# A change to a kernel

A Trainium2 kernel in Tile. Each change is traced through the code before it is run; then its result is given, and at the end why.

## The inputs

From the reference program:

~~~python
D_MODEL = 1024
BATCH = 1
SEQ = 256
DEPTH = 2
MLA_HEADS = 8
QK_NOPE = 64
QK_ROPE = 32
V_HEAD = 64
Q_LORA = 256
KV_LORA = 256
ROPE_THETA = 10000.0
ATTN_BLOCK = 128
SC_GROUPS = 8
SC_WIDTH = 512
SC_K = 3
CF_GROUPS = 8
CF_WIDTH = 512
CF_K = 31
GM_GROUPS = 4
GM_WIDTH = 512
GM_CHUNK = 128
N_BRANCH = 4
FFN_HIDDEN = -(-8 * D_MODEL // (3 * 256)) * 256
N_IN = Q_LORA + KV_LORA + QK_ROPE + 3 * SC_WIDTH + 2 * CF_WIDTH + 2 * GM_WIDTH + N_BRANCH * D_MODEL
EPS = 1e-6
kernel_name = "hybrid_gated_parallel_encoder"
_drawn_inputs = setup_inputs
def setup_inputs(seed: int = 0) -> dict:
    key = jax.random.key(seed)
    ks = iter(jax.random.split(key, 40))
    def nrm(shape, scale):
        return jax.random.normal(next(ks), shape, jnp.float32) * scale
    def gain(shape):
        return 1.0 + nrm(shape, 0.05)
    L, D = DEPTH, D_MODEL
    x = jax.random.normal(next(ks), (BATCH, SEQ, D), jnp.float32)
    offs = jax.random.randint(next(ks), (BATCH, 1), 0, SEQ, dtype=jnp.int32)
    positions = jnp.arange(SEQ, dtype=jnp.int32)[None, :] + offs
    return {
        "x": x,
        "positions": positions,
        "norm_mix_pre": gain((L, D)),
        "w_in": nrm((L, D, N_IN), D ** -0.5),
        "mla_q_norm": gain((L, Q_LORA)),
        "w_uq": nrm((L, Q_LORA, MLA_HEADS * (QK_NOPE + QK_ROPE)), Q_LORA ** -0.5),
        "mla_kv_norm": gain((L, KV_LORA)),
        "w_ukv": nrm((L, KV_LORA, MLA_HEADS * (QK_NOPE + V_HEAD)), KV_LORA ** -0.5),
        "w_o_mla": nrm((L, MLA_HEADS * V_HEAD, D), (MLA_HEADS * V_HEAD) ** -0.5),
        "sc_conv_w": nrm((L, SC_K, SC_WIDTH), SC_K ** -0.5),
        "w_o_sc": nrm((L, SC_WIDTH, D), SC_WIDTH ** -0.5),
        "cf_conv_w": nrm((L, CF_K, CF_WIDTH), CF_K ** -0.5),
        "cf_conv_b": nrm((L, CF_WIDTH), 0.02),
        "cf_ln_g": gain((L, CF_WIDTH)),
        "cf_ln_b": nrm((L, CF_WIDTH), 0.02),
        "w_o_cf": nrm((L, CF_WIDTH, D), CF_WIDTH ** -0.5),
        "gm_ln_g": gain((L, GM_WIDTH)),
        "gm_ln_b": nrm((L, GM_WIDTH), 0.02),
        "gm_ws": nrm((L, GM_GROUPS, GM_CHUNK, GM_CHUNK), GM_CHUNK ** -0.5),
        "gm_bs": 1.0 + nrm((L, GM_GROUPS, GM_CHUNK), 0.02),
        "w_o_gm": nrm((L, GM_WIDTH, D), GM_WIDTH ** -0.5),
        "gate_b": nrm((L, N_BRANCH, D), 0.02),
        "w_out": nrm((L, D, D), D ** -0.5),
        "norm_mix_post": gain((L, D)),
        "norm_ffn_pre": gain((L, D)),
        "w_ffn_in": nrm((L, D, 2 * FFN_HIDDEN), D ** -0.5),
        "w_ffn_out": nrm((L, FFN_HIDDEN, D), FFN_HIDDEN ** -0.5),
        "norm_ffn_post": gain((L, D)),
    }
def setup_inputs(seed=0):
    import zlib
    import numpy as np
    out = dict(_drawn_inputs(seed))
    spreads = {}
    factors = {'mla_q_norm': 8.0,
     'mla_kv_norm': 7.617,
     'cf_conv_b': 3.09,
     'cf_ln_b': 5.963,
     'gm_ln_b': 5.527,
     'gm_bs': 5.712,
     'gate_b': 5.902,
     'cf_ln_g': 3.222,
     'gm_ln_g': 3.612}
    for name, (base, spread) in spreads.items():
        noise = np.random.default_rng([zlib.crc32(name.encode()), seed]).standard_normal(out[name].shape)
        drawn = base * np.exp(spread * noise) if base else spread * noise
        out[name] = __import__('jax').numpy.asarray(drawn.astype(out[name].dtype))
    for name, factor in factors.items():
        out[name] = (out[name] * factor).astype(out[name].dtype)
    return out
~~~

## The kernel

This version passes the check below. Parts that the changes do not touch are left out, as marked.

~~~python
import math
from contextlib import ExitStack
import numpy as np
import concourse.bass as bass
import concourse.tile as tile
from concourse import mybir
from concourse.masks import make_identity
from concourse._compat import with_exitstack
F32 = mybir.dt.float32
F32R = mybir.dt.float32r
I32 = mybir.dt.int32
AF = mybir.ActivationFunctionType
ALU = mybir.AluOpType
AX = mybir.AxisListType
P = 128
L = 2
D = 1024
S = 256
T = S // P
KD = D // P
H = 8
DN = 64
DR = 32
DQ = DN + DR
CFK = 31
CPAD = CFK // 2
FH = 2816
EPS = 1e-6
NCOL = 148
KG = L * NCOL
UW = 2048
ROOM = 64
LEADS = (0, 6, 9, 12, 21)
FIRST = 544
O_CQ, O_CKV, O_KR = 0, 256, 512
O_SCB, O_SCC, O_SCX = 544, 1056, 1568
O_CFA, O_CFG, O_GMU, O_GMV, O_GATE = 2080, 2592, 3104, 3616, 4128
BRANCHES = (("sc", 1), ("gm", 3), ("mla", 0), ("cf", 2))
def unit_list():
    u = []
    def add(src, r0, r1, cols):
        u.append((src, r0, r1, cols))
    kr = (list(range(0, 256)) + list(range(512, 528)) + list(range(256, 512)) + list(range(528, 544)))
    for r0, r1 in ((0, 384), (384, 768), (768, 1024)):
        add("w_in", r0, r1, kr)
    for r0 in (0, 512):
        add("w_in", r0, r0 + 512, slice(O_GMV, O_GMV + 512))
    for j in range(2):
        for o in (O_CFG, O_CFA):
            add("w_in", 0, D, slice(o + 256 * j, o + 256 * (j + 1)))
    for j in range(2):
        add("w_in", 0, D, slice(O_GMU + 256 * j, O_GMU + 256 * (j + 1)))
    add("w_uq", 0, 256, slice(0, 768))
    add("w_ukv", 0, 256, slice(0, 1024))
    for j in range(2):
        for o in (O_SCC, O_SCX):
            add("w_in", 0, D, slice(o + 256 * j, o + 256 * (j + 1)))
    for j in range(2):
        add("w_in", 0, D, slice(O_SCB + 256 * j, O_SCB + 256 * (j + 1)))
    for b, gi in BRANCHES:
        for n in range(2):
            o = O_GATE + gi * D + 512 * n
            for r0 in (0, 512):
                add("w_in", r0, r0 + 512, slice(o, o + 512))
            add("w_o_" + b, 0, 512, slice(512 * n, 512 * (n + 1)))
    for n in range(2):
        for r0 in (0, 512):
            add("w_out", r0, r0 + 512, slice(512 * n, 512 * (n + 1)))
    for o in (0, FH):
        for r0 in (0, 512):
            add("w_ffn_in", r0, r0 + 512, slice(o, o + 512))
    for j in range(2, FH // 256):
        for o in (0, FH):
# ... lines 74 to 77 left out
def unit_width(u):
    _, r0, r1, cols = u
    n = len(cols) if isinstance(cols, list) else cols.stop - cols.start
    return (r1 - r0) // P * n
@with_exitstack
def hybrid_encoder(ctx: ExitStack, tc: tile.TileContext, wts, x_in, pos, invf, cols, rows, wst, out):
    nc = tc.nc
    clock = [0.7]
    at = {"ACT": 0.7, "DVE": 0.7, "POOL": 0.7, "SP": 0.7}
    dma = [1.5]
    done, last, touch = {}, {}, {}
    def mark(d, r, t):
        k = d.setdefault(r[0], {})
        k[r[1:]] = max(k.get(r[1:], 0.0), t)
    def when(d, r):
        return max([t for (lo, hi), t in d.get(r[0], {}).items() if lo < r[2] and r[1] < hi], default=0.0)
    pending = {e: [] for e in at}
    seq = [0]
    nested = [0]
    opened = {}
    def isap(v):
        return hasattr(v, "tensor") and hasattr(v, "shape")
    def width(a):
        n = 1
        for d in a.shape[1:]:
            n *= d
        return n
    def region(a):
        r = a.ap[1:]
        lo = a.offset
        return a.name, lo, lo + sum(abs(st) * (n - 1) for st, n in r) + 1
    def cost_act(op, outs, ins):
        return width(outs[0]) / 1200.0 + 0.195 + 0.05 * (len(ins) > 1) + 0.19 * (len(outs) > 1)
    def cost_dve(op, outs, ins):
        sb = all(a.space == bass.MemoryType.SB for a in ins)
        n = max(width(a) for a in (*outs, *ins[:1]))
        if op in ("tensor_copy", "tensor_scalar") and sb:
            n /= 2
        return n / 960.0 + 0.16 + 0.05 * (op == "scalar_tensor_tensor")
    def cost_pool(op, outs, ins):
        return 0.57 if op == "tensor_tensor" else 0.28
    class Op:
        def ready(self):
            return max([self.since] + [when(done, v) for v in self.ins] + [when(last, v) for v in self.outs])
        def order(self):
            return (self.rank() if callable(self.rank) else self.rank), self.n
    def clashes(outs, ins):
        found = []
        for regs, writes in ((outs, True), (ins, False)):
            for n, lo, hi in regs:
                for p in touch.get(n, ()):
                    if any(m == n and a < hi and lo < b for m, a, b in (p.outs + p.ins if writes else p.outs)):
                        found.append(p)
        return found
    class Engine:
        def __init__(self, eng, key, cost):
            self.eng, self.key, self.cost = eng, key, cost
        def __getattr__(self, op):
            f = getattr(self.eng, op)
            def run(*a, **k):
                rank, then, after = k.pop("rank", 1), k.pop("then", None), k.pop("after", [])
                aps = [v for v in (*a, *k.values()) if isap(v)]
                outs = [k.get("out", aps[0])] + [k[n] for n in ("accum_out",) if n in k]
                ins = [v for v in aps if not any(v is o for o in outs)]
                o = Op()
                seq[0] += 1
                o.n, o.key, o.rank, o.then, o.left, o.since = seq[0], self.key, rank, then, True, clock[0]
                o.cost = self.cost(op, outs, ins)
                o.emit = lambda: f(*a, **k)
# ... lines 147 to 153 left out
    def issue(o):
# ... lines 155 to 159 left out
        at[e] = t = max(at[e], o.ready()) + o.cost
# ... lines 161 to 164 left out
        o.emit()
        if o.then:
            o.then(t)
    def event(until):
        best = None
        for e, ops in pending.items():
            if not ops or at[e] > until:
                continue
            free = [(max(o.ready(), at[e]), o) for o in ops if not any(d.left for d in o.deps)]
            if not free:
                continue
            t = min(f[0] for f in free)
            if t <= until and (best is None or t < best[0]):
                best = t, min((o for f, o in free if f <= t + 0.01), key=Op.order)
        if best is None:
            return False
        issue(best[1])
        return True
    def pump(until):
        while event(until):
            pass
    def urge(ops):
        for o in ops:
            if o.left and o.rank != -1:
                o.rank = -1
                urge(o.deps)
    def flush(ops):
        if any(o.left for o in ops):
            urge(ops)
            t = clock[0]
            while any(o.left for o in ops):
                t += 0.1
                pump(t)
    class Tensor:
        def step(self, out, ins, us):
            regs, to = [region(v) for v in ins], region(out)
            flush(clashes([to], regs))
# ... lines 202 to 214 left out
        def matmul(self, out, lhsT, rhs, **k):
            n = width(out)
            self.step(out, (lhsT, rhs), n / 2400.0 + 0.0133 if rhs.dtype == F32R else n / 600.0 + 0.006 if n > 64 else 0.14)
            nc.tensor.matmul(out, lhsT, rhs, **k)
        def transpose(self, out, in_, identity):
            self.step(out, (in_,), 0.109 if clock[0] > 9.0 else 0.171)
            nc.tensor.transpose(out=out, in_=in_, identity=identity)
    act, dve, pool, sp, pe = Engine(nc.scalar, "ACT", cost_act), Engine(nc.vector, "DVE", cost_dve), Engine(nc.gpsimd, "POOL", cost_pool), Engine(nc.sync, "SP", lambda *a: 0.1), Tensor()
    cp = ctx.enter_context(tc.tile_pool(name="cp", bufs=1))
    wp = ctx.enter_context(tc.tile_pool(name="wp", bufs=1))
    sb = ctx.enter_context(tc.tile_pool(name="sb", bufs=1))
    ps = ctx.enter_context(tc.tile_pool(name="ps", bufs=1, space=bass.MemoryType.PSUM))
    B_RAW, B_HI, B_SLOT, B_BIG, B_GAIN = 4, 5, 25, 2, 2
    WARM = 16
    STEP = 7.0
    NEAR = 0
    FAST = -0.5
    cnt = [0]
    def nm(s):
        cnt[0] += 1
        return f"{s}_{cnt[0]}"
    def slot(dt=F32, s="s"):
        return sb.tile([P, 512], dt, tag="s", name=nm(s), bufs=B_SLOT)
    def big(s="h"):
        return sb.tile([P, D], F32, tag="big", name=nm(s), bufs=B_BIG)
    def small(n, s="c"):
        return sb.tile([P, n], F32, tag=f"c{n}", name=nm(s), bufs=6 if n < 8 else 4)
    rings = {"pb": [], "psd": []}
    held = set()
    def oldest(tag):
        return next(b for b in rings[tag] if b not in held)
    def psum(tag, s, hold):
        b = ps.tile([P, 512], F32, tag=tag, name=nm(s), bufs=4)
        n = b[:, 0:1].name
        if len(rings[tag]) == 4:
            old = oldest(tag)
            rings[tag].remove(old)
            flush(list(touch.get(old, ())))
            opened[n] = max(last.get(old, {}).values(), default=0.0) + 0.05
        rings[tag].append(n)
        if hold:
            held.add(n)
        return b
    def bank(s="pb", hold=False):
        return psum("pb", s, hold)
    def sbank(s="psd", hold=False):
        return psum("psd", s, hold)
    def load(dst, src, after=0.0):
        nc.sync.dma_start(dst, src)
        n = 4.0 * width(dst) * dst.shape[0]
        dma[0] = max(dma[0], clock[0] + 1.0, after + 1.0) + n / 400e3 + 0.15
        mark(done, region(dst), dma[0] + 1.8)
    units = unit_list()
    widths = [unit_width(u) for u in units]
    offs = [0]
    for w in widths:
        offs.append(offs[-1] + w)
    NU = len(units)
    stands = [u for u in range(NU) if units[u][2] - units[u][1] == D]
    leads = {stands[k] for k in LEADS}
    def phase(i):
        u = i % NU
        return (2 if u in leads else 1 if u in stands else 0) * ROOM // 4
    class Weights:
        def __init__(self):
            self.nd = self.ns = self.n = self.nf = 0
            self.raw, self.parts = {}, {}
        def load(self, i, t=0.0):
            l, u = divmod(i, NU)
            w, after = widths[u], t
            t = wp.tile([P, UW], F32, tag="raw", name=nm("raw"), bufs=B_RAW)
            o = (l * offs[-1] + offs[u]) * P
            src = wts[o : o + w * P].rearrange("(p w) -> p w", w=w)
            step = FIRST if i == 0 else w
            for c in range(0, w, step):
                load(t[:, c : c + step], src[:, c : c + step], after)
            self.raw[i] = t
        def split(self, i):
            w = widths[i % NU]
            both = wp.tile([P, 2 * UW + ROOM], F32R, tag="hl", name=nm("hl"), bufs=B_HI)
            at0 = phase(i)
            h, lo = both[:, at0 : at0 + UW], both[:, UW + at0 : 2 * UW + at0]
            raw = self.raw.pop(i)
            step = FIRST if i == 0 else 1024
            self.parts[i] = (h, lo)
            spans = [(c, min(w, c + step)) for c in range(0, w, step)]
            def rank():
                return 0 if i <= self.n + NEAR else 3
            for c, e in spans:
                act.copy(h[:, c:e], raw[:, c:e], rank=rank)
                dve.tensor_tensor(lo[:, c:e], raw[:, c:e], h[:, c:e], op=ALU.subtract, rank=rank, then=self.more if e == w else None)
        def more(self, t=0.0):
            if self.nd < L * NU:
                self.load(self.nd, t)
                self.nd += 1
                self.fill()
        def fill(self):
            while self.ns < min(self.nf + B_HI, self.nd):
                self.ns += 1
                self.split(self.ns - 1)
        def use(self, n):
            i = self.n
            self.n += 1
            while i not in self.parts:
                flush(list(pending["DVE"][:1]))
            w = widths[i % NU]
            return tuple(a[:, :w].rearrange("p (k n) -> p k n", n=n) for a in self.parts.pop(i))
        def free(self, n=1):
            self.nf += n
            self.fill()
    W = Weights()
    def split(hi, lo, src, rank=1):
        act.copy(hi, src, rank=rank)
        dve.tensor_tensor(lo, src, hi, op=ALU.subtract, rank=rank)
    def group(o, terms, first=True, last=True):
        n = len(terms)
        for i, (lh, ll, rh, rl) in enumerate(terms):
            pe.matmul(o, lh, rh, start=(first and i == 0), stop=False)
            pe.matmul(o, lh, rl, start=False, stop=False)
            pe.matmul(o, ll, rh, start=False, stop=(last and i == n - 1))
            poll()
    def transposes(o, ins, rows_out=P):
        for j, a in enumerate(ins):
            pe.transpose(out=o[:rows_out, j * P : (j + 1) * P], in_=a, identity=ident)
    mhalf = cp.tile([P, 2], F32, name="mhalf")
    pool.memset(mhalf, -0.5)
    warm = cp.tile([P, 2], F32, name="warm")
    act.activation(warm, mhalf, AF.Gelu_apprx_tanh)
    def rstd_of(r, ms, eps=EPS, rank=1):
        pool.tensor_scalar(r, ms, eps, None, op0=ALU.add, rank=rank)
        pool.tensor_tensor(r, r, mhalf[:, : ms.shape[-1]], op=ALU.pow, rank=rank)
    x = cp.tile([P, T, D], F32, name="x")
    def gain(l, i):
        g = sb.tile([P, D], F32, tag="gain", name=nm("gain"), bufs=B_GAIN)
        load(g, rows[l : l + 1, i * D : (i + 1) * D].partition_broadcast(P))
        return g
    def brow(l, i):
        g = slot(s="brow")
        o = 4 * D + 512 * i
        load(g, rows[l : l + 1, o : o + 512].partition_broadcast(P))
        return g
    def gate_row(l, gi, n):
        g = slot(s="brow")
        o = 4 * D + 4 * 512 + D * gi + 512 * n
        load(g, rows[l : l + 1, o : o + 512].partition_broadcast(P))
        return g
    for c in (slice(0, 512), slice(512, D)):
        load(x[:, 0, c], x_in[0:P, c])
    cos = cp.tile([P, T, 16], F32, name="cos")
    sin = cp.tile([P, T, 16], F32, name="sin")
    g_col = cos[:, 0, :KD]
    nc.scalar.dma_start(g_col, cols[:, KG : KG + KD])
    mark(done, region(g_col), 3.4)
    g_wide = sb.tile([P, D], F32, tag="gain", name="g_wide", bufs=B_GAIN).rearrange("p (k n) -> p k n", n=P)
    for j in range(2):
        k = slice(4 * j, 4 * j + 4)
        dve.tensor_copy(g_wide[:, k, :], g_col[:, k].rearrange("p (k o) -> p k o", o=1).broadcast_to([P, 4, P]))
    for _ in range(2):
        W.load(W.nd)
        W.nd += 1
    load(x[:, 1, :], x_in[P : 2 * P, :])
    for _ in range(2):
        W.load(W.nd)
        W.nd += 1
    qk0 = brow(0, 0)
    ident = cp.tile([P, P], F32, name="ident")
    make_identity(nc, ident)
    colt = cp.tile([P, L, NCOL], F32, name="colt")
    hcol = cp.tile([P, L, 124], F32, name="hcol")
    pii = sb.tile([P, T], I32, tag="pii", name="pii")
    fr = small(16, "fr")
    def tables():
        load(colt, cols[:, :KG].rearrange("p (l n) -> p l n", n=NCOL))
        for t in range(T):
            load(pii[:, t : t + 1], pos[0, t * P : (t + 1) * P].rearrange("(p o) -> p o", o=1))
        load(fr, invf)
    def rope_tables():
        pi = small(T, "pi")
        dve.tensor_copy(pi, pii)
        ang = small(T * 16, "ang")
        n = small(T * 16, "n")
        for t in range(T):
            dve.tensor_scalar(ang[:, t * 16 : (t + 1) * 16], fr, pi[:, t : t + 1], None, op0=ALU.mult)
        magic = 12582912.0
        dve.tensor_scalar(n, ang, float(np.float32(1.0 / (2 * math.pi))), None, op0=ALU.mult)
        dve.tensor_scalar(n, n, magic, None, op0=ALU.add)
        dve.tensor_scalar(n, n, magic, None, op0=ALU.subtract)
        c1 = 6.28125
        c2 = math.floor((2 * math.pi - c1) * 2**20) / 2**20
        c3 = 2 * math.pi - c1 - c2
        for c in (c1, c2, c3):
            dve.scalar_tensor_tensor(ang, n, -c, ang, op0=ALU.mult, op1=ALU.add)
        lim = 3.1415925
        dve.tensor_scalar(ang, ang, lim, -lim, op0=ALU.min, op1=ALU.max)
        act.activation(sin.rearrange("p t f -> p (t f)"), ang, AF.Sin)
        dve.scalar_tensor_tensor(n, ang, -1.0, ang, op0=ALU.mult, op1=ALU.max)
        dve.tensor_scalar(n, n, -1.0, math.pi / 2, op0=ALU.mult, op1=ALU.add)
        act.activation(cos.rearrange("p t f -> p (t f)"), n, AF.Sin)
    hth = cp.tile([P, T, KD, P], F32R, name="hth")
    htl = cp.tile([P, T, KD, P], F32R, name="htl")
    def pre_norm(t, g):
# ... lines 416 to 419 left out
        for j in range(2):
            c = slice(512 * j, 512 * (j + 1))
            act.activation(h[:, c], x[:, t, c], AF.Square, scale=D ** -0.5, accum_out=ss[:, j : j + 1], rank=FAST)
            if j == 0:
                pool.tensor_scalar(s1, ss[:, 0:1], EPS, None, op0=ALU.add, rank=FAST)
        rstd_of(r, ss[:, 1:2], s1, rank=FAST)
        if callable(g):
            g = g()
        for j in range(2):
            c = slice(512 * j, 512 * (j + 1))
            dve.scalar_tensor_tensor(h[:, c], x[:, t, c], r, g[j] if isinstance(g, list) else g[:, c], op0=ALU.mult, op1=ALU.mult, rank=FAST)
        def turn():
            for j in range(2):
                yield need(h)
                b = sbank()
                transposes(b, [h[:, 512 * j + P * k : 512 * j + P * (k + 1)] for k in range(4)])
                bv = b.rearrange("p (k n) -> p k n", n=P)
                split(hth[:, t, 4 * j : 4 * j + 4, :], htl[:, t, 4 * j : 4 * j + 4, :], bv, FAST)
        return turn()
    def post_norm(t, banks, g, store=False):
        y = big()
        ss = small(2)
        s1 = small(1)
        r = small(1)
        for j in range(2):
            c = slice(512 * j, 512 * (j + 1))
            sq = slot(s="sq")
            q = act.activation(sq, banks[j], AF.Square, scale=D ** -0.5, accum_out=ss[:, j : j + 1], rank=FAST)
            if j == 0:
                pool.tensor_scalar(s1, ss[:, 0:1], EPS, None, op0=ALU.add, rank=FAST)
            dve.tensor_tensor(y[:, c], banks[j], g[:, c], op=ALU.mult, rank=FAST, after=[q])
        rstd_of(r, ss[:, 1:2], s1, rank=FAST)
        for j in range(2):
            c = slice(512 * j, 512 * (j + 1))
            dve.scalar_tensor_tensor(x[:, t, c], y[:, c], r, x[:, t, c], op0=ALU.mult, op1=ALU.add, rank=FAST)
            if store:
                sp.dma_start(out[t * P : (t + 1) * P, c], x[:, t, c])
    pre = {}
    def ht(t, k):
        return hth[:, t, k, :], htl[:, t, k, :]
    def b_unit():
        wh, wl = W.use(256)
        b = bank()
        for f in range(2):
            c = slice(f * P, (f + 1) * P)
            o = b[:, f * S : (f + 1) * S].rearrange("p (t n) -> p t n", n=P)
            group(o, [(wh[:, k, c], wl[:, k, c], hth[:, :, k, :], htl[:, :, k, :]) for k in range(KD)])
        W.free()
        return b
    waiting = []
    order = [0]
    def need(*aps, after=0.0):
        return clock[0] + after, aps
    def start(g):
        order[0] += 1
        waiting.append([order[0], g, (0.0, ())])
        return g
    def ready(w):
        due, aps = w[2]
        if due > clock[0]:
            return False
        for a in aps:
            if when(done, region(a)) > clock[0] or clashes((), [region(a)]):
                return False
        if len(rings["psd"]) < 4:
            return True
        b = oldest("psd")
        return not touch.get(b) and max(last.get(b, {}).values(), default=0.0) <= clock[0]
    def poll():
        nested[0] += 1
        moved = True
        while moved:
            moved = False
            for w in list(waiting):
                if ready(w):
                    w[2] = next(w[1], None)
                    if w[2] is None:
                        waiting.remove(w)
                    moved = True
                    break
        nested[0] -= 1
    def drain(g):
        nested[0] += 1
        for w in waiting:
            if w[1] is g:
                waiting.remove(w)
                for _ in g:
                    pass
                break
        nested[0] -= 1
    rope_done = []
    def ft2(t):
        return t.rearrange("p (f n) -> p f n", f=2)
    def layer(l):
        cw = hcol[:, l, 0:124].rearrange("p (f k) -> p f k", k=CFK)
        cfb = colt[:, l, 124:128]
        cfg_, cfbb = colt[:, l, 128:132], colt[:, l, 132:136]
        scw = colt[:, l, 136:148].rearrange("p (f k) -> p f k", k=3)
        ops = {}
        qc = [slot(F32R, "cth") for _ in range(2)]
        ql = [slot(F32R, "ctl") for _ in range(2)]
        vn = []
        krs = []
        def mla_pre(t, b0, b1):
            ss = small(2)
            r = small(2)
            cn = slot(s="cn")
            kr = small(DR, "kr")
            for j, b in enumerate((b0, b1)):
                act.activation(cn[:, 256 * j : 256 * (j + 1)], b[:, :256], AF.Square, scale=1.0 / 16, accum_out=ss[:, j : j + 1])
                act.copy(kr[:, 16 * j : 16 * (j + 1)], b[:, 256:272])
            rstd_of(r, ss)
            for j, b in enumerate((b0, b1)):
                c = slice(256 * j, 256 * (j + 1))
                dve.scalar_tensor_tensor(cn[:, c], b[:, :256], r[:, j : j + 1], norm_qk[:, c], op0=ALU.mult, op1=ALU.mult)
            krs.append(kr)
            return cn
        def mla_tr(t, cn):
            yield need(cn)
            b = sbank()
            transposes(b, [cn[:, P * k : P * (k + 1)] for k in range(4)])
            for j in range(2):
                o = slice(t * P, (t + 1) * P)
                split(ft2(qc[j])[:, :, o], ft2(ql[j])[:, :, o], b[:, 256 * j : 256 * (j + 1)].rearrange("p (f n) -> p f n", f=2))
        def layer_stats(src):
            st = small(6, "st")
            mv = small(2, "mv")
            r = small(1)
            dve.bn_stats(st, src)
            dve.bn_aggr(mv, st)
            rstd_of(r, mv[:, 1:2])
            return mv, r
        def gm_pre(t, b):
            gv = slot(s="gv")
            act.activation(gv, b, AF.Gelu_apprx_tanh)
            mv, r = layer_stats(gv)
            dve.scalar_tensor_tensor(gv, gv, mv[:, 0:1], gm[0], op0=ALU.subtract, op1=ALU.mult)
            dve.scalar_tensor_tensor(gv, gv, r, gm[1], op0=ALU.mult, op1=ALU.add)
            vn.append(gv)
        ua, uv = [], []
        norm_qk = brow(l, 0) if l else qk0
        gm = []
        def gm_rows():
            gm.extend(brow(l, i) for i in (1, 2, 3))
            gm.append(slot(s="wst"))
            load(gm[3], wst[l])
        trs = []
        def compressed(t):
            drain(pre[t])
            bs = [bank(), bank()]
            for u in range(3):
                if t == 0:
                    ua.append(W.use(544))
                wh, wl = ua[u]
                ks = range(3 * u, min(KD, 3 * u + 3))
                for p in range(3):
                    for k in ks:
                        a, w = (ht(t, k)[p == 1], (wh, wl)[p == 2])
                        for n in range(2):
                            c = slice(272 * n, 272 * (n + 1))
                            pe.matmul(bs[n][:, :272], a, w[:, k % 3, c], start=(k == 0 and p == 0), stop=(k == KD - 1 and p == 2))
                        poll()
                if t == T - 1:
                    W.free()
            trs.append(start(mla_tr(t, mla_pre(t, *bs))))
        def gated(t):
            b = bank()
            for u in range(2):
                if t == 0:
                    uv.append(W.use(512))
                group(b, [ht(t, 4 * u + k) + (uv[u][0][:, k, :], uv[u][1][:, k, :]) for k in range(4)], u == 0, u == 1)
                if t == T - 1:
                    W.free()
            gm_pre(t, b)
        steps = [(compressed, t) for t in range(T)] + [(gated, t) for t in range(T)]
        if l == 0:
            first()
            for f, t in steps:
                if f is gated and t == 0:
                    gm_rows()
                    tables()
                f(t)
        else:
            gm_rows()
            for f, t in steps[::2] + steps[1::2]:
                f(t)
        if not rope_done:
            dve.tensor_scalar(hcol, colt[:, :, 0:124], 0.5, None, op0=ALU.mult)
            rope_done.append(True)
            rope_tables()
        zc = [slot(s="zc") for _ in range(2)]
        yc = [slot(s="yc") for _ in range(2)]
        for j in range(2):
            b = b_unit()
            th = slot(s="th")
            act.activation(th, b, AF.Tanh, scale=0.5)
            b = b_unit()
            dve.scalar_tensor_tensor(zc[j], th, 1.0, b, op0=ALU.add, op1=ALU.mult)
        def split_op(name, j, src):
            hi, lo = slot(F32R, name + "h"), slot(F32R, name + "l")
            split(hi, lo, src)
            ops[name][j] = (ft2(hi), ft2(lo))
        def cf_gen():
            ops["cf"] = [None, None]
            for j in range(2):
                y = ft2(yc[j])
                for f in range(2):
                    ff = 2 * j + f
                    act.activation(y[:, f, :], ft2(zc[j])[:, f, :], AF.Identity, bias=cfb[:, ff : ff + 1], scale=cw[:, ff, CPAD : CPAD + 1])
            for k in range(CFK):
                if k == CPAD:
                    continue
                a, e = max(0, CPAD - k), min(S, S + CPAD - k)
                for j in range(2):
                    y = ft2(yc[j])
                    for f in range(2):
                        ff = 2 * j + f
                        dve.scalar_tensor_tensor(y[:, f, a:e], ft2(zc[j])[:, f, a + k - CPAD : e + k - CPAD], cw[:, ff, k : k + 1], y[:, f, a:e], op0=ALU.mult, op1=ALU.add, rank=2)
            so = [slot(s="cfo") for _ in range(2)]
            xns = []
            for t in range(T):
# ... lines 641 to 645 left out
                xn = slot(s="xn")
                dve.tensor_scalar(xn, b, mv[:, 0:1], r, op0=ALU.subtract, op1=ALU.mult)
                xns.append(xn)
            for t in range(T):
# ... lines 650 to 653 left out
                for f in range(4):
                    act.activation(ft2(so[f // 2])[:, f % 2, tt], b[:, P * f : P * (f + 1)], AF.Silu, bias=cfbb[:, f : f + 1], scale=cfg_[:, f : f + 1])
            for j in range(2):
                split_op("cf", j, so[j])
        g_cf = start(cf_gen())
        ug = []
        for j in range(2):
            b = b_unit()
            u = slot(s="gu")
            act.activation(u, b, AF.Gelu_apprx_tanh)
            ug.append(u)
        def gm_gen():
            ops["gm"] = [None, None]
            for j in range(2):
                yield need(*vn, gm[3])
# ... lines 669 to 676 left out
                for t in range(T):
                    tt = slice(t * P, (t + 1) * P)
                    dve.tensor_tensor(ft2(y)[:, :, tt], ft2(b)[:, :, tt], bsb, op=ALU.add)
                dve.tensor_tensor(y, y, ug[j], op=ALU.mult)
                split_op("gm", j, y)
        g_gm = start(gm_gen())
# ... lines 683 to 686 left out
        def q3(a):
            return a[:, :384].rearrange("p (h d) -> p h d", d=DQ)
        def rope(dst1, dst2, r1, r2, c, s):
            n = 1
            for d in r1.shape[1:]:
                n *= d
            tmp = slot(s="rt")
            tv = [tmp[:, n * i : n * (i + 1)] for i in range(4)]
            if len(r1.shape) == 3:
                tv = [a.rearrange("p (h d) -> p h d", d=16) for a in tv]
            dve.tensor_tensor(tv[0], r1, c, op=ALU.mult)
            dve.tensor_tensor(tv[1], r2, s, op=ALU.mult)
            dve.tensor_tensor(tv[2], r2, c, op=ALU.mult)
            dve.tensor_tensor(tv[3], r1, s, op=ALU.mult)
            dve.tensor_tensor(dst1, tv[0], tv[1], op=ALU.subtract)
            dve.tensor_tensor(dst2, tv[2], tv[3], op=ALU.add)
        def ct(j, t, k):
            c = slice(t * P, (t + 1) * P)
            return ft2(qc[j])[:, k, c], ft2(ql[j])[:, k, c]
        for t in range(T):
            q = []
            for n in range(2):
                b = bank()
                c = slice(384 * n, 384 * (n + 1))
                group(b[:, :384], [ct(0, t, k) + (uqh[:, k, c], uql[:, k, c]) for k in range(2)])
                qq = slot(s="q")
                act.copy(qq[:, :384], b[:, :384])
                q.append(qq)
            qs.append(q)
        W.free()
        ukh, ukl = W.use(1024)
        for t in range(T):
            ks = [slot(s="k") for _ in range(2)]
            v = slot(s="v")
            for n in range(2):
                b = bank()
                c = slice(512 * n, 512 * (n + 1))
                group(b, [ct(1, t, k) + (ukh[:, k, c], ukl[:, k, c]) for k in range(2)])
                bv = b.rearrange("p (h d) -> p h d", d=2 * DN)
                act.copy(q3(ks[n])[:, :, 0:DN], bv[:, :, 0:DN])
                act.copy(v[:, 256 * n : 256 * (n + 1)].rearrange("p (h d) -> p h d", d=DN), bv[:, :, DN:])
            kss.append(ks)
            vs.append(v)
        W.free()
        def mla_gen():
            ops["mla"] = [None, None]
            scale = DQ ** -0.5
            for t in range(T):
# ... lines 735 to 745 left out
            for hp in range(4):
# ... lines 747 to 749 left out
                s = slot(s="kT")
                act.copy(s[:DQ, :], b[:DQ, :])
                kT.append(s[:DQ, :].rearrange("p (h n) -> p h n", h=2))
            qT = {}
            for t in range(T):
                for hh in range(2):
# ... lines 756 to 758 left out
                    s = slot(s="qT")
                    act.copy(s[:DQ, :], b[:DQ, :])
                    for j in range(4):
                        qT[t, 4 * hh + j] = s[:DQ, P * j : P * (j + 1)]
# ... lines 763 to 778 left out
            def turn(t, hp):
                p = pts[t, hp]
                yield need(p)
                b = sbank()
                transposes(b, [p[:, P * i : P * (i + 1)] for i in range(4)])
                pt = slot(s="pt")
                act.copy(pt, b)
                pts[t, hp] = pt
# ... lines 787 to 804 left out
            def finish(t, hp):
                if hp == 3:
                    yield need(outs[t])
                    b = sbank()
                    transposes(b, [outs[t][:, P * i : P * (i + 1)] for i in range(4)])
                    for j in range(2):
                        c = slice(t * P, (t + 1) * P)
                        split(ft2(oT[0][j])[:, :, c], ft2(oT[1][j])[:, :, c], b[:, 256 * j : 256 * (j + 1)].rearrange("p (f n) -> p f n", f=2))
# ... lines 813 to 849 left out
        def m_turn(t, n):
            yield need(ms[t, n])
            tt = slice(t * P, (t + 1) * P)
            b = sbank()
            transposes(b, [ms[t, n][:, P * i : P * (i + 1)] for i in range(4)])
            for j in range(2):
                hi, lo = ft2(mh[2 * n + j])[:, :, tt], ft2(ml[2 * n + j])[:, :, tt]
                src = b[:, 256 * j : 256 * (j + 1)].rearrange("p (f n) -> p f n", f=2)
                act.mul(hi, src, 0.5)
                dve.scalar_tensor_tensor(lo, src, 0.5, hi, op0=ALU.mult, op1=ALU.subtract)
        side = {"gm": g_gm, "mla": g_mla, "cf": g_cf}
        turns = {}
        for bi, (name, gi) in enumerate(BRANCHES):
            for n in range(2):
                gb = gate_row(l, gi, n)
                bs = [bank() for _ in range(T)]
                for u in range(2):
                    wh, wl = W.use(512)
                    for t in range(T):
                        group(bs[t], [ht(t, 4 * u + k) + (wh[:, k, :], wl[:, k, :]) for k in range(4)], u == 0, u == 1)
                    W.free()
                gts = []
                for t in range(T):
                    gt = slot(s="gt")
                    dve.tensor_tensor(gt, bs[t], gb, op=ALU.add)
                    act.activation(gt, gt, AF.Tanh, scale=0.5)
                    gts.append(gt)
                if n == 0 and name in side:
                    drain(side[name])
                wh, wl = W.use(512)
                op = ops[name]
                for t in range(T):
                    tt = slice(t * P, (t + 1) * P)
                    b = bank()
                    group(b, [(op[k // 2][0][:, k % 2, tt], op[k // 2][1][:, k % 2, tt], wh[:, k, :], wl[:, k, :]) for k in range(4)])
                    m = ms[t, n]
                    if bi == 0:
                        dve.scalar_tensor_tensor(m, gts[t], 1.0, b, op0=ALU.add, op1=ALU.mult)
                    else:
                        dve.scalar_tensor_tensor(gts[t], gts[t], 1.0, b, op0=ALU.add, op1=ALU.mult)
                        dve.tensor_tensor(m, m, gts[t], op=ALU.add)
                    if bi == 3:
# ... lines 892 to 895 left out
        for t in range(T):
            tt = slice(t * P, (t + 1) * P)
            bs = [bank() for _ in range(2)]
            for u in range(2):
                drain(turns[t, u])
                for n in range(2):
                    wh, wl = wo[2 * n + u]
                    group(bs[n], [(ft2(mh[2 * u + k // 2])[:, k % 2, tt], ft2(ml[2 * u + k // 2])[:, k % 2, tt], wh[:, k, :], wl[:, k, :]) for k in range(4)], u == 0, u == 1)
                    if t == T - 1:
                        W.free()
# ... lines 906 to 908 left out
        def f_turn(t, f, hs, ls):
            tt = slice(t * P, (t + 1) * P)
            n = 2 * len(hs)
            yield need(f)
            b = sbank()
            transposes(b, [f[:, P * i : P * (i + 1)] for i in range(n)])
            for j in range(len(hs)):
                split(ft2(hs[j])[:, :, tt], ft2(ls[j])[:, :, tt], b[:, 256 * j : 256 * (j + 1)].rearrange("p (f n) -> p f n", f=2))
        def hidden(n):
            hs, ls = [slot(F32R, "fh") for _ in range(n)], [slot(F32R, "fl") for _ in range(n)]
            fh.extend(hs)
            fl.extend(ls)
            return hs, ls
        hs, ls = hidden(2)
        wf = [W.use(512) for _ in range(4)]
        for t in range(T):
            drain(pre[t])
            bs = []
            for n in range(2):
                b = bank()
                for u in range(2):
                    wh, wl = wf[2 * n + u]
                    group(b, [ht(t, 4 * u + k) + (wh[:, k, :], wl[:, k, :]) for k in range(4)], u == 0, u == 1)
                    if t == T - 1:
                        W.free()
                bs.append(b)
            f = slot(s="f")
            act.activation(f, bs[0], AF.Silu)
            dve.tensor_tensor(f, f, bs[1], op=ALU.mult)
            fts.append(start(f_turn(t, f, hs, ls)))
        for j in range(2, FH // 256):
            b = b_unit()
            f = slot(s="f")
            act.activation(f, b, AF.Silu)
            b = b_unit()
            dve.tensor_tensor(f, f, b, op=ALU.mult)
            hs, ls = hidden(1)
            split(hs[0], ls[0], f)
        g_post = gain(l, 3)
        g_next = gain(l + 1, 0) if l + 1 < L else None
        NF = FH // 256
        TAIL = 4
        acc = [[(bank if t == 0 else sbank)("acc", True) for _ in range(2)] for t in range(T)]
        def ffn_out(t, j, w, ns=(0, 1)):
            tt = slice(t * P, (t + 1) * P)
            for k in range(2):
                lh, ll = ft2(fh[j])[:, k, tt], ft2(fl[j])[:, k, tt]
                st, sp = (j == 0 and k == 0), (j == NF - 1 and k == 1)
                for n in ns:
                    c = slice(512 * n, 512 * (n + 1))
                    o = acc[t][n]
                    pe.matmul(o, lh, w[0][:, k, c], start=st, stop=False)
                    pe.matmul(o, lh, w[1][:, k, c], start=False, stop=False)
                    pe.matmul(o, ll, w[0][:, k, c], start=False, stop=sp)
                    poll()
# ... lines 964 to 973 left out
        for t in range(T):
            for n in range(2):
                for j in range(TAIL):
                    ffn_out(t, NF - TAIL + j, wt[j], (n,))
                    if t == T - 1 and n == 1:
                        W.free()
            post_norm(t, acc[t], g_post, g_next is None)
            held.difference_update(b.name for b in acc[t])
            if g_next is not None:
                pre[t] = start(pre_norm(t, g_next))
    g_pre = [sbank("g", True) for _ in range(2)]
    def warmed():
        wb = bank("warm")
        def warm(n):
            for _ in range(n):
                pe.transpose(out=wb[:, :P], in_=ident, identity=ident)
        warm(WARM)
        for j in range(2):
            transposes(g_pre[j], [g_wide[:, 4 * j + k, :] for k in range(4)])
        warm(WARM // 2)
        return g_pre
    def first():
        W.nf = 1 - B_HI
        W.fill()
        pre[0] = start(pre_norm(0, warmed))
        drain(pre[0])
        W.free(B_HI - 1)
        pre[1] = start(pre_norm(1, g_pre))
        held.difference_update(b.name for b in g_pre)
    for l in range(L):
        layer(l)
    pump(1e9)
def kernel(**inputs):
    import concourse.bacc as _bacc
    import concourse.tile as _tile
    from concourse import mybir as _mybir
    from concourse.bass_utils import run_bass_kernel_spmd as _run
    a = {k: np.asarray(v) for k, v in inputs.items()}
    src = dict(a)
    def load(dst, src):
        nc.sync.dma_start(dst, src)
    units = unit_list()
    parts = []
    for l in range(L):
        for name, r0, r1, cols in units:
            w = src[name][l][r0:r1, cols]
            parts.append(w.reshape(-1, P, w.shape[1]).transpose(1, 0, 2).reshape(-1))
    wts = np.concatenate(parts)
    def colmajor(v):
        return v.reshape(-1, P).T
    cl = []
    for l in range(L):
        cl.append(a["cf_conv_w"][l].reshape(CFK, 4, P).transpose(2, 1, 0).reshape(P, -1))
        cl.append(colmajor(a["cf_conv_b"][l]))
        cl.append(colmajor(a["cf_ln_g"][l]))
        cl.append(colmajor(a["cf_ln_b"][l]))
        cl.append(a["sc_conv_w"][l].reshape(3, 4, P).transpose(2, 1, 0).reshape(P, -1))
    cl.append(colmajor(a["norm_mix_pre"][0]))
    rows = [
        np.concatenate([a["norm_mix_pre"][l], a["norm_mix_post"][l], a["norm_ffn_pre"][l], a["norm_ffn_post"][l],
                        a["mla_q_norm"][l], a["mla_kv_norm"][l], a["gm_ln_g"][l], a["gm_ln_b"][l], a["gm_bs"][l].reshape(-1), a["gate_b"][l].reshape(-1)])
        for l in range(L)
    ]
    inv = np.float32(10000.0) ** (-np.arange(0, DR, 2, dtype=np.float32) / np.float32(DR))
    host = {
        "wts": wts,
        "x": a["x"].reshape(S, D),
        "positions": a["positions"],
        "inv_freq": np.broadcast_to(inv.astype(np.float32), (P, 16)),
        "cols": np.concatenate(cl, axis=1),
        "rows": np.stack(rows),
        "wst": a["gm_ws"].transpose(0, 3, 1, 2).reshape(L, P, 512),
    }
    nc = _bacc.Bacc("TRN2", target_bir_lowering=False, num_devices=1)
    arrays, args = {}, []
    for name, v in host.items():
        v = np.ascontiguousarray(v)
        arrays[f"in_{name}_dram"] = v
        args.append(nc.dram_tensor(f"in_{name}_dram", v.shape, _mybir.dt.from_np(v.dtype), kind="ExternalInput").ap())
    o = nc.dram_tensor("out_0_dram", (S, D), F32, kind="ExternalOutput").ap()
    with _tile.TileContext(nc) as tc, tc.manual_schedule(engines={_mybir.EngineType.PE, _mybir.EngineType.SP, _mybir.EngineType.Activation, _mybir.EngineType.DVE, _mybir.EngineType.Pool}):
        hybrid_encoder(tc, *args, o)
    r = _run(nc, [arrays], core_ids=[0])
    return r.results[0]["out_0_dram"].reshape(1, S, D)
~~~

## The check

Each version is built for the chip and then run in the instruction-level simulator with its race detector on. The run must end, and the outputs must be finite and agree with the reference within bounds. A version can fail by a data race, a semaphore race, a deadlock, NaN or inf, wrong values, a read of memory that it has not written, or a refusal by the build. The simulator fills memory that was never written with NaN and refuses most reads of bytes that still belong to an earlier tile. Tile gives a tile its slot at its first write; tiles of one tag take their slots in the order in which the code first writes them, while other ready work may be reordered; a deadlock over slots is found when the kernel is built.

## Change 1, to the kernel above

~~~diff
--- before.py
+++ after.py
@@ -30,7 +30,7 @@
 KG = L * NCOL
 UW = 2048
 ROOM = 64
-LEADS = (0, 6, 9, 12, 21)
+LEADS = (0, 6, 9, 12)
 FIRST = 544
 O_CQ, O_CKV, O_KR = 0, 256, 512
 O_SCB, O_SCC, O_SCX = 544, 1056, 1568
@@ -238,7 +238,7 @@
     def big(s="h"):
         return sb.tile([P, D], F32, tag="big", name=nm(s), bufs=B_BIG)
     def small(n, s="c"):
-        return sb.tile([P, n], F32, tag=f"c{n}", name=nm(s), bufs=6 if n < 8 else 4)
+        return sb.tile([P, n], F32, tag=f"c{n}", name=nm(s), bufs=6 if n < 8 else 4 if n < 16 else 2)
     rings = {"pb": [], "psd": []}
     held = set()
     def oldest(tag):
@@ -272,9 +272,9 @@
     NU = len(units)
     stands = [u for u in range(NU) if units[u][2] - units[u][1] == D]
     leads = {stands[k] for k in LEADS}
-    def phase(i):
+    def places(i):
         u = i % NU
-        return (2 if u in leads else 1 if u in stands else 0) * ROOM // 4
+        return (1056, 16) if u in leads else (16, 1040) if u in stands else (0, 1024)
     class Weights:
         def __init__(self):
             self.nd = self.ns = self.n = self.nf = 0
@@ -291,18 +291,17 @@
             self.raw[i] = t
         def split(self, i):
             w = widths[i % NU]
-            both = wp.tile([P, 2 * UW + ROOM], F32R, tag="hl", name=nm("hl"), bufs=B_HI)
-            at0 = phase(i)
-            h, lo = both[:, at0 : at0 + UW], both[:, UW + at0 : 2 * UW + at0]
+            both = wp.tile([P, 2 * (UW + ROOM)], F32R, tag="hl", name=nm("hl"), bufs=B_HI)
+            h, lo = both[:, : UW + ROOM], both[:, UW + ROOM :]
             raw = self.raw.pop(i)
             step = FIRST if i == 0 else 1024
             self.parts[i] = (h, lo)
-            spans = [(c, min(w, c + step)) for c in range(0, w, step)]
+            spans = [(c, min(w, c + step), places(i)[c // 1024] - c // 1024 * 1024) for c in range(0, w, step)]
             def rank():
                 return 0 if i <= self.n + NEAR else 3
-            for c, e in spans:
-                act.copy(h[:, c:e], raw[:, c:e], rank=rank)
-                dve.tensor_tensor(lo[:, c:e], raw[:, c:e], h[:, c:e], op=ALU.subtract, rank=rank, then=self.more if e == w else None)
+            for c, e, g in spans:
+                act.copy(h[:, c + g : e + g], raw[:, c:e], rank=rank)
+                dve.tensor_tensor(lo[:, c + g : e + g], raw[:, c:e], h[:, c + g : e + g], op=ALU.subtract, rank=rank, then=self.more if e == w else None)
         def more(self, t=0.0):
             if self.nd < L * NU:
                 self.load(self.nd, t)
@@ -318,6 +317,8 @@
             while i not in self.parts:
                 flush(list(pending["DVE"][:1]))
             w = widths[i % NU]
+            if i % NU in stands:
+                return tuple(tuple(a[:, o : o + w // 2].rearrange("p (k n) -> p k n", n=P) for o in places(i)) for a in self.parts.pop(i))
             return tuple(a[:, :w].rearrange("p (k n) -> p k n", n=n) for a in self.parts.pop(i))
         def free(self, n=1):
             self.nf += n
@@ -380,7 +381,7 @@
     ident = cp.tile([P, P], F32, name="ident")
     make_identity(nc, ident)
     colt = cp.tile([P, L, NCOL], F32, name="colt")
-    hcol = cp.tile([P, L, 124], F32, name="hcol")
+    cp.tile([P, 56], F32, name="even")
     pii = sb.tile([P, T], I32, tag="pii", name="pii")
     fr = small(16, "fr")
     def tables():
@@ -461,9 +462,8 @@
         wh, wl = W.use(256)
         b = bank()
         for f in range(2):
-            c = slice(f * P, (f + 1) * P)
             o = b[:, f * S : (f + 1) * S].rearrange("p (t n) -> p t n", n=P)
-            group(o, [(wh[:, k, c], wl[:, k, c], hth[:, :, k, :], htl[:, :, k, :]) for k in range(KD)])
+            group(o, [(wh[f][:, k, :], wl[f][:, k, :], hth[:, :, k, :], htl[:, :, k, :]) for k in range(KD)])
         W.free()
         return b
     waiting = []
@@ -511,7 +511,7 @@
     def ft2(t):
         return t.rearrange("p (f n) -> p f n", f=2)
     def layer(l):
-        cw = hcol[:, l, 0:124].rearrange("p (f k) -> p f k", k=CFK)
+        cw = colt[:, l, 0:124].rearrange("p (f k) -> p f k", k=CFK)
         cfb = colt[:, l, 124:128]
         cfg_, cfbb = colt[:, l, 128:132], colt[:, l, 132:136]
         scw = colt[:, l, 136:148].rearrange("p (f k) -> p f k", k=3)
@@ -604,7 +604,7 @@
             for f, t in steps[::2] + steps[1::2]:
                 f(t)
         if not rope_done:
-            dve.tensor_scalar(hcol, colt[:, :, 0:124], 0.5, None, op0=ALU.mult)
+            dve.tensor_scalar(colt[:, :, 0:124], colt[:, :, 0:124], 0.5, None, op0=ALU.mult)
             rope_done.append(True)
             rope_tables()
         zc = [slot(s="zc") for _ in range(2)]
@@ -1017,7 +1017,10 @@
     for l in range(L):
         for name, r0, r1, cols in units:
             w = src[name][l][r0:r1, cols]
-            parts.append(w.reshape(-1, P, w.shape[1]).transpose(1, 0, 2).reshape(-1))
+            w = w.reshape(-1, P, w.shape[1])
+            if r1 - r0 == D:
+                w = w.reshape(KD, P, -1, P).transpose(2, 0, 1, 3).reshape(-1, P, P)
+            parts.append(w.transpose(1, 0, 2).reshape(-1))
     wts = np.concatenate(parts)
     def colmajor(v):
         return v.reshape(-1, P).T
~~~

### Trace

1. The diff, hunk by hunk.
   - `LEADS` loses 21; this feeds `leads` only.
   - `small`: `bufs` becomes 2 for n >= 16 (tags `c16`, `c32`). Tags below 16 keep 6 or 4.
   - `phase(i)` becomes `places(i)`, a pair of column starts.
   - `Weights.split`: the `hl` tile grows from 4160 to 4224 columns, 5 slots; each span gains a shift `g`.
   - `use`: full-height units return halves `wh[f]`, each [P, 8, 128].
   - `hcol` goes; a [P, 56] tile named `even` enters `cp`.
   - `b_unit` indexes `wh[f][:, k, :]`.
   - `cw` reads `colt`; the 0.5 scale is done in place on `colt[:, :, 0:124]`.
   - The host reorders full-height units to half-major.

2. `LEADS` and `places`. Printed full-height units: 4 (cf), 2 (gmu), 4 (sc), 2 (scb), then two for each j from 2 to 10, which is 18. That gives 30, if the left-out lines 74 to 77 only complete that loop. Index 12 exists. Each such unit is 256 columns wide, so w = 8*256 = 2048.

3. Do the shifted spans stay inside `h` (2112 columns) and not overlap?
   - Lead: c = 0 gives g = 1056, columns 1056..2080; c = 1024 gives g = 16 - 1024 = -1008, columns 16..1040. Disjoint and in range.
   - Other full-height unit: 16..1040, then g = 1040 - 1024 = 16, columns 1040..2064.
   - Ordinary unit: `(0, 1024)` gives g = 0 twice. For i = 0, step 544 and w = 1632: c = 0, 544, 1088, with c // 1024 = 0, 0, 1, so g = 0 throughout.
   The last span still has `e == w`, so `then=self.more` fires once.

4. Does the host layout match? `w.reshape(-1, P, 256)` is (8, 128, 256). `reshape(KD, P, -1, P)` is (k, p, f, n); `transpose(2, 0, 1, 3)` gives (f, k, p, n), merged to (16, 128, 128); the final transpose gives (p, f*8+k, n). Raw column f*1024 + k*128 + n is therefore half f. `use` reads `a[:, o : o + w // 2]` at `places(i)[f]`, where step 3 put that half. `wh[f][:, k, :]` is the same 128x128 block that `wh[:, k, c]` was. Operand types and extents in the matmul are unchanged.

5. The conv weights. `dve.tensor_scalar(colt[:, :, 0:124], colt[:, :, 0:124], 0.5, ...)` runs once, guarded by `rope_done`, for both layers. Input and output coincide exactly rather than partly. The Trainium skill's VectorE page warns about partial overlap under the two-port mode; here each element is read and written at one address. Columns 124 to 147 are untouched, and `cw` is the only printed reader of 0:124. `tables()` loads `colt` before this op in layer 0. Part of `cf_gen` is left out.

6. Space, in bytes per partition.
   - `cp` before: 8 + 8 + 8192 + 128 + 128 + 512 + 1184 + 992 + 8192 + 8192 = 27536.
   - `wp`: 32768 + 5*16640 = 115968.
   - `sb`: 51200 + 8192 + 8192 + 8 + 24 + 48 + 144 + 256 + 512 = 68576.
   - Sum 212080 against about 208 KiB (224 KiB less 16 KiB).
   - Change: +1280 (`hl`), -992, +224, -128 (`c16`), -256 (`c32`) = +128, giving 212208, with about 600 left.
   Left-out tags and slot padding keep the total from being formed exactly. Growth is 128, so a refusal is possible but not shown.

7. Which tiles share `c32`, now 2 slots? `kr = small(DR, "kr")` has DR = 32, once per `mla_pre`. `ang = small(T * 16, "ang")` and `n = small(T * 16, "n")` are also 32. Layer 0's printed code thus makes kr0, kr1, ang, n: four tiles, exactly the old four slots. `c16` has only `fr`, which is harmless.

8. Can kr0 be released before `ang` needs a slot? kr is written by `act.copy(kr[:, 16 * j : 16 * (j + 1)], b[:, 256:272])` and kept by `krs.append(kr)`. No printed code from there through `rope_tables()` reads `krs`, and no lines are left out in that stretch. Its reader lies later, in the rotary part of the attention (`mla_gen`, partly left out). `rope` is itself defined after `rope_tables()` has been called, and takes `c, s`, the cos and sin tables. Those are written by `act.activation(cos..., n, AF.Sin)` and its sin twin, which read `n` and `ang`.

9. Could the program's own scheduler emit `ang` before kr0, so the order reverses?
   - Banks of tag `pb` in layer 0 are: warm, two for compressed(0), two for compressed(1), gated(0), gated(1).
   - The fifth bank retires warm. The sixth and seventh, in `gated`, retire both banks of compressed(0), and `flush(list(touch.get(old, ())))` issues every op on them, including both copies into kr0.
   - This is before `rope_tables()` is called. kr0 therefore holds one slot before `ang` exists.

10. The remaining slot. `ang` and `n` are live together: `dve.tensor_scalar(n, ang, ...)` writes `n` from `ang`, then `scalar_tensor_tensor(ang, n, -c, ang, ...)` needs both. kr1 also needs a slot. Even if kr1 were issued after the tables, kr0 + ang + n is three live tiles on two slots. In the ordinary order, kr0 and kr1 fill both, and the first write of `ang` waits for kr0's release.

11. The cycle: kr0's release waits for its last reader; that reader belongs to code recorded after the rope tables, and its rotation needs cos and sin; those need `ang` and `n`; they need kr0's slot. The Vector queue, strict FIFO in the Trainium skill's account, also has the `ang` write ahead of the later `dve` ops in `rope`. Layer 1's printed code makes only kr0 and kr1, so for those two slots would have been enough.

12. Remaining place: `even` is never written or read. It can neither expose unwritten bytes nor hold up a release. Its call assigns no variable but carries a name, as `mhalf` does.

13. Weighing. The weight relayout, the in-place scale and the halves close by arithmetic. The byte sum leaves a little room. The `c32` cut is certain on every schedule derived above: three tiles must live at once on two slots, with the release behind its own dependents. The forecast is a slot deadlock, reported while the kernel is built.

Verdict before the run: it deadlocks (chance of passing: 4 in 100).

### Result

The version deadlocked.

~~~text
DeadlockException: Deadlock detected!
Tile raw_80_540 (needed by I-541, InstDMACopy from kernel.py::263) is waiting for a slot of tag 'raw' of pool 'wp' (bufs=4); all of that tag's slots are held by raw_45_335, raw_57_387, raw_59_417, raw_66_452.
Tile ang_73_476 (needed by I-527, InstTensorScalarPtr from kernel.py::146) is waiting for a slot of tag 'c32' of pool 'sb' (bufs=2); all of that tag's slots are held by kr_39_273, kr_51_361.
If the tiles on a line above must be live at the same time, raise bufs= for their tag or give some of them another tag.
  line 1057, in kernel: with _tile.TileContext(nc) as tc, tc.manual_schedule(engines={_mybir.EngineType.PE, _mybir.EngineType.SP, _mybir.EngineType.Activation, _mybir.EngineType.DVE, _mybir.EngineType.Pool}):
~~~

## Trying a fix

Steps 10 and 11 found this: `ang_73_476` waits on tag `c32`, bufs 2, held by `kr_39_273` and `kr_51_361`. The `raw_80_540` line is likely its consequence, with splits behind the stalled Vector write. The tables can be computed in `sin` and `cos`, sparing both `c32` tiles.

~~~diff
--- before.py
+++ after.py
@@ -393,6 +393,6 @@
         pi = small(T, "pi")
         dve.tensor_copy(pi, pii)
-        ang = small(T * 16, "ang")
-        n = small(T * 16, "n")
+        ang = sin.rearrange("p t f -> p (t f)")
+        n = cos.rearrange("p t f -> p (t f)")
         for t in range(T):
             dve.tensor_scalar(ang[:, t * 16 : (t + 1) * 16], fr, pi[:, t : t + 1], None, op0=ALU.mult)
@@ -408,8 +408,8 @@
         lim = 3.1415925
         dve.tensor_scalar(ang, ang, lim, -lim, op0=ALU.min, op1=ALU.max)
-        act.activation(sin.rearrange("p t f -> p (t f)"), ang, AF.Sin)
         dve.scalar_tensor_tensor(n, ang, -1.0, ang, op0=ALU.mult, op1=ALU.max)
         dve.tensor_scalar(n, n, -1.0, math.pi / 2, op0=ALU.mult, op1=ALU.add)
-        act.activation(cos.rearrange("p t f -> p (t f)"), n, AF.Sin)
+        act.activation(ang, ang, AF.Sin)
+        act.activation(n, n, AF.Sin)
     hth = cp.tile([P, T, KD, P], F32R, name="hth")
     htl = cp.tile([P, T, KD, P], F32R, name="htl")
~~~

Printed code now makes only two `c32` tiles in a layer, matching two slots, and adds no space. The sine overwrites `ang` only after `n` has taken its absolute value. The early gain columns in `cos` are read before the tables, and the conflict tracking orders the reuse. The main risk is a `c32` tile in the left-out attention lines; the byte total is a smaller one. Chance of passing: 77 in 100.

The patched version passed the check.

The run confirms that the patch cures the fault: `ang` and `n` no longer take `c32` slots, and the pass covers the in-place sines and the rest of change 1; nothing was run on a chip. Both cuts of `small` stay. Given up is an overlap: the sine of `ang` now waits until `n` has taken its absolute value. That the `raw` wait followed from the `c32` wait is borne out, since nothing about `raw` was edited.

## Why change 1 failed

The deciding rule is that a tile's first write waits for a slot of its tag, so when no slot is free, at least one slot of that tag must be released by code that does not depend on that write. The message shows the wait. Before the change, four slots for the four printed `c32` tiles of layer 0 let each of those tiles be first written without waiting for another of them to be released. That the last reader of `kr` needs `cos` and `sin` is likely, as that code is left out.

On a chip. The build stops while the instructions are being ordered, so no program exists and nothing reaches a chip.

The trace in hindsight. The cause was reached: steps 7 to 11 decided it. Recounted from the printed lines, 27536 + 115968 + 68576 gives 212080 bytes before and 212208 after, and the left-out tags and padding stay outside that sum. The message settles the order left open in step 10, since both slots are held by `kr` tiles. Steps 8 and 11 rest on the left-out attention code for the last reader of `kr`, and step 2 on the left-out unit lines for its 30 units. The trace did not foresee the `raw` line of the message. The patched version keeps the relayout of steps 3 and 4, the in-place scaling of step 5 and the unused `even` tile of step 12, and adds no space to the sum of step 6; its pass bears them out together, none of them alone.

To carry over. When a helper builds a pool tag from a size and its `bufs` is cut, list every call that yields that size under any name, and check whether the tiles first written early are released only by code that depends on the later ones.
